# A change to a kernel

A Trainium2 kernel in Tile. Each change is traced through the code before it is run; then its result is given, and at the end why.

## The inputs

From the reference program:

~~~python
D_MODEL = 2048
BATCH = 1
SEQ = 128
DEPTH = 1
DEC_BATCH = 1
DEC_SEQ = 256
PAST_LEN = 128
GRID_W = 64
N_DIR = 2
A_W = D_MODEL // 2
B_W = D_MODEL - A_W
DK_A = 128
DV_A = 128
H_A = A_W // DV_A
DV_B = 256
DK_B = DV_B // 2
H_B = B_W // DV_B
CONV_W = 3
CHUNK = 64
FFN = 4 * D_MODEL
EPS = 1e-6
SPLIT_SIZES = (3 * A_W, A_W, N_DIR * H_A, N_DIR * H_A,
               H_B * DK_B, H_B * DK_B, B_W, B_W, N_DIR * H_B, N_DIR * H_B)
PROJ_W = sum(SPLIT_SIZES)
kernel_name = "hybrid_deltanet_mlstm_diffusion_step"
_drawn_inputs = setup_inputs
def setup_inputs(seed: int = 0) -> dict:
    key = jax.random.key(seed)
    ks = jax.random.split(key, 32)
    nrm = jax.random.normal
    d = D_MODEL
    dt = jnp.exp(jax.random.uniform(ks[17], (DEPTH, N_DIR, H_A), minval=np.log(1e-3), maxval=np.log(1e-1)))
    return {
        'x_prompt': nrm(ks[0], (BATCH, SEQ, d), jnp.float32),
        'x_sample': nrm(ks[1], (DEC_BATCH, DEC_SEQ, d), jnp.float32),
        'state_delta': 0.05 * nrm(ks[2], (DEC_BATCH, DEPTH, N_DIR, H_A, DK_A, DV_A), jnp.float32),
        'state_mlstm_C': 0.1 * nrm(ks[3], (DEC_BATCH, DEPTH, N_DIR, H_B, DK_B, DV_B), jnp.float32),
        'state_mlstm_n': 0.1 * nrm(ks[4], (DEC_BATCH, DEPTH, N_DIR, H_B, DK_B), jnp.float32),
        'state_mlstm_m': 0.5 * nrm(ks[5], (DEC_BATCH, DEPTH, N_DIR, H_B), jnp.float32),
        'c': nrm(ks[6], (DEC_BATCH, d), jnp.float32),
        'c_ctx': nrm(ks[7], (d,), jnp.float32),
        'w_ada': 0.5 * d ** -0.5 * nrm(ks[8], (DEPTH, d, 6 * d), jnp.float32),
        'b_ada': 0.01 * nrm(ks[9], (DEPTH, 6 * d), jnp.float32),
        'norm_mix_pre': 1.0 + 0.05 * nrm(ks[10], (DEPTH, d), jnp.float32),
        'norm_mix_post': 1.0 + 0.05 * nrm(ks[11], (DEPTH, d), jnp.float32),
        'norm_ffn_pre': 1.0 + 0.05 * nrm(ks[12], (DEPTH, d), jnp.float32),
        'norm_ffn_post': 1.0 + 0.05 * nrm(ks[13], (DEPTH, d), jnp.float32),
        'w_in': d ** -0.5 * nrm(ks[14], (DEPTH, d, PROJ_W), jnp.float32),
        'conv_w': CONV_W ** -0.5 * nrm(ks[15], (DEPTH, 3 * A_W, CONV_W), jnp.float32),
        'a_log': jnp.log(jax.random.uniform(ks[16], (DEPTH, N_DIR, H_A), minval=1.0, maxval=16.0)),
        'dt_bias': dt + jnp.log(-jnp.expm1(-dt)),
        'norm_a': 1.0 + 0.05 * nrm(ks[18], (DEPTH, DV_A), jnp.float32),
        'mlstm_ibias': -1.0 + 0.1 * nrm(ks[19], (DEPTH, N_DIR, H_B), jnp.float32),
        'mlstm_fbias': jax.random.uniform(ks[20], (DEPTH, N_DIR, H_B), minval=3.0, maxval=6.0),
        'norm_b': 1.0 + 0.05 * nrm(ks[21], (DEPTH, DV_B), jnp.float32),
        'w_out': d ** -0.5 * nrm(ks[22], (DEPTH, d, d), jnp.float32),
        'w_ffn1': d ** -0.5 * nrm(ks[23], (DEPTH, d, FFN), jnp.float32),
        'w_ffn2': FFN ** -0.5 * nrm(ks[24], (DEPTH, FFN, d), jnp.float32),
    }
def setup_inputs(seed=0):
    import zlib
    import numpy as np
    out = dict(_drawn_inputs(seed))
    spreads = {}
    factors = {'state_delta': 3.509,
     'state_mlstm_C': 8.0,
     'state_mlstm_n': 8.0,
     'state_mlstm_m': 8.0,
     'norm_mix_post': 3.918,
     'norm_ffn_pre': 3.9,
     'norm_ffn_post': 3.881,
     'norm_a': 5.056,
     'norm_b': 6.202}
    for name, (base, spread) in spreads.items():
        noise = np.random.default_rng([zlib.crc32(name.encode()), seed]).standard_normal(out[name].shape)
        drawn = base * np.exp(spread * noise) if base else spread * noise
        out[name] = __import__('jax').numpy.asarray(drawn.astype(out[name].dtype))
    for name, factor in factors.items():
        out[name] = (out[name] * factor).astype(out[name].dtype)
    return out
~~~

## The kernel

This version passes the check below. Parts that the changes do not touch are left out, as marked.

~~~python
import math
from contextlib import ExitStack
from types import SimpleNamespace
import numpy as np
import concourse.bacc as bacc
import concourse.bass as bass
import concourse.tile as tile
from concourse import mybir
from concourse.bass_utils import run_bass_kernel_spmd
# ... lines 10 to 15 stand in the diff
PSUM = bass.MemoryType.PSUM
DRAM = bass.MemoryType.DRAM
P = 128
D = 2048
NK = D // P
NT = 3
TOK = NT * P
HA = 8
HB = 4
DVB = 256
# ... lines 26 to 30 left out
C_Q, C_K, C_V, C_AG = 0, 1024, 2048, 3072
# ... lines 32 to 34 left out
TSEL = ((0, 0, 128), (1, 128, 384))
def setup(S):
    nc, tc, A = S.nc, S.tc, S.A
# ... lines 38 to 52 stand in the diff
    nc.vector.memset(c.ones, 1.0)
    zer = tp.tile([P, P], F32, name="zer")
    nc.vector.memset(zer, 0.0)
    c.tri, c.mneg = [], []
    for d in range(2):
# ... lines 58 to 61 left out
        c.tri.append(t)
        m = cp.tile([P, P], F32, name=f"mneg{d}")
        nc.gpsimd.affine_select(out=m, in_=zer, compare_op=ALU.is_ge, fill=NEG, base=0,
                                pattern=[[sgn, P]], channel_multiplier=-sgn)
# ... lines 66 to 71 stand in the diff
    ps = S.pm.tile([P, 512], F32, tag="m", name="ps_c")
    crs = tp.tile([32, P], F32, name="crs")
    nc.scalar.activation(crs, crow, AF.Silu)
    nc.tensor.transpose(ps[:, 0:32], crs, c.ident[0:32, 0:32])
    c.scz = cp.tile([P, NK, 32], F32, name="scz")
# ... lines 77 to 79 left out
    ps = S.pm.tile([P, 512], F32, tag="m", name="ps_p")
# ... lines 81 to 87 left out
def setup2(S):
    nc, A, c, cp = S.nc, S.A, S.c, S.cp
    c.cw = cp.tile([P, 24, 3], F32, name="cw")
    nc.scalar.dma_start(c.cw, A.conv_w[0].rearrange("(b p) j -> p b j", p=P))
    c.na = cp.tile([P, 1], F32, name="na")
# ... lines 93 to 110 left out
def ada_steps(S, sec, c0, n=512):
    nc, c = S.nc, S.c
    ps = S.pa.tile([P, 512], F32, tag="a", name="ps_ada")
    kn = 1024 // n
    for kc in range(NK // kn):
        raw = S.wp.tile([P, kn, n], F32, tag="raw", name="raw_ada", bufs=S.nraw)
        nc.sync.dma_start(raw, S.A.w_ada[0, kc * kn * P:(kc + 1) * kn * P, sec * D + c0:sec * D + c0 + n]
                          .rearrange("(k p) n -> p k n", p=P))
        for kk in range(kn):
# ... lines 120 to 129 left out
    ps = S.pa.tile([P, 512], F32, tag="a", name="ps_col")
    for i in range(m):
        nc.tensor.matmul(ps[:, 2 * i:2 * i + 2], lhsT=row[:, P * i:P * i + P], rhs=c.sel, start=True, stop=True)
    pv = ps[:, 0:2 * m].rearrange("p (k v) -> p k v", v=2)
# ... lines 134 to 138 left out
        tmp = S.wk.tile([P, m, 2], F32, tag="adatmp", name="adatmp")
        nc.vector.tensor_tensor(tmp, pv, bias, op=ALU.add)
        post = c.pcol[:, P + 16 * (sec // 3) + k0:][:, 0:m].unsqueeze(2).to_broadcast([P, m, 2])
        nc.vector.tensor_tensor(c.gcol[sec // 3][:, :, k0:k0 + m].rearrange("p v k -> p k v"), tmp, post, op=ALU.mult)
    else:
        tmp = S.wk.tile([P, m, 2], F32, tag="adatmp", name="adatmp")
        nc.vector.tensor_tensor(tmp, pv, bias, op=ALU.add)
# ... lines 146 to 148 left out
def fill(S, n=None):
    if n is None:
        S.credit += S.rate
        n = int(S.credit)
        S.credit -= n
    while n > 0 and S.todo:
        try:
            next(S.todo[0])
            n -= 1
# ... lines 158 to 163 stand in the diff
    gate_rows(S, i)
    yield
def gate_rows(S, i):
    nc, c = S.nc, S.c
    ps = S.pa.tile([P, 512], F32, tag="a", name="ps_gr")
# ... lines 169 to 177 left out
    nc.gpsimd.tensor_tensor(r, v, S.c.nhalf.to_broadcast([P, n]), op=ALU.pow)
    return r
def build_hT(S, xs, kt, which, diag=None):
    nc, c = S.nc, S.c
    ps = S.pm.tile([P, 512], F32, tag="m", name="ps_hT")
# ... lines 183 to 192 left out
    hi, lo = S.hT(kt)
    nc.scalar.copy(hi, h)
    nc.vector.tensor_tensor(lo, h, hi.bitcast(F32), op=ALU.subtract)
def diag_of(S, r, t):
    d = S.wk.tile([P, P], F32, tag="diag", name="diag", bufs=3)
    S.nc.vector.tensor_scalar(d, S.c.ident, r, None, op0=ALU.mult)
    return d
def alloc_act(S):
    hh = [[S.hp.tile([P, 8, TOK], F32R, tag=f"h{a}{b}", name=f"h{a}{b}") for b in range(2)] for a in range(2)]
    return lambda kt: (hh[kt // 8][0][:, kt % 8, :], hh[kt // 8][1][:, kt % 8, :])
def wchunk(S, srcs):
    nc = S.nc
    raw = S.wp.tile([P, 2, 512], F32, tag="raw", name="raw", bufs=S.nraw)
    o = 0
    for ap in srcs:
        n = ap.shape[1]
        nc.sync.dma_start(raw[:, :, o:o + n], ap.rearrange("(k p) n -> p k n", p=P))
        o += n
# ... lines 211 to 217 stand in the diff
    ns = 4 if fm else 3
    psum = psum or (lambda s: S.pg.tile([P, 512], F32, tag="g", name="ps_g"))
    ps = [None] * ns
    for i, kp in enumerate(kps):
        hi, lo = wchunk(S, wsrc(kp))
        for s in range(ns):
            if ps[s] is None:
                ps[s] = psum(s)
            for kk in range(2):
                ah, al = act(2 * kp + kk)
                st = i == 0 and kk == 0
                sp = i == len(kps) - 1 and kk == 1
                if fm:
                    w = slice(s * P, s * P + P)
                    o = ps[s][:, 0:TOK]
                    nc.tensor.matmul(o, lhsT=hi[:, kk, w], rhs=al, start=st, stop=False)
                    nc.tensor.matmul(o, lhsT=hi[:, kk, w], rhs=ah, start=False, stop=False)
                    nc.tensor.matmul(o, lhsT=lo[:, kk, w], rhs=ah, start=False, stop=sp)
                else:
                    w = slice(s * P, s * P + P)
                    o = ps[s]
                    nc.tensor.matmul(o, lhsT=al[:, w], rhs=hi[:, kk, :], start=st, stop=False)
                    nc.tensor.matmul(o, lhsT=ah[:, w], rhs=hi[:, kk, :], start=False, stop=False)
                    nc.tensor.matmul(o, lhsT=ah[:, w], rhs=lo[:, kk, :], start=False, stop=sp)
            if i == len(kps) - 1:
                evac(s, ps[s])
        fill(S)
def wcols(w, c0, n=512):
    return lambda kp: [w[kp * 256:(kp + 1) * 256, c0:c0 + n]]
def phase1(S):
    nc, tc, A, c = S.nc, S.tc, S.A, S.c
    S.hT = alloc_act(S)
    S.bqk = [S.mp.tile([P, 2, TOK], F32, tag=f"bqk{h}", name=f"bqk{h}") for h in range(HB)]
    S.vaug = [S.mp.tile([P, HB, DVB + 1], F32, tag=f"vaug{t}", name=f"vaug{t}") for t in range(NT)]
    with tc.tile_pool(name="p1", bufs=1, reuse_waits="tile") as p1:
# ... lines 253 to 259 left out
        for t in range(NT):
            junk = p1.tile([P, D], F32, tag="junk", name="junk", bufs=1)
# ... lines 262 to 266 left out
        w_in = A.w_in[0]
        NP = 8
        S.todo = [ada_steps(S, sec, 256 * p, 256) for p in range(NP) for sec in range(2)]
        S.rate = 2.0
        for p in range(NP):
            if p == 0:
# ... lines 273 to 280 stand in the diff
                else:
                    nc.vector.tensor_tensor(dst, src, dst, op=ALU.add)
# ... lines 283 to 288 left out
            kps = (p,)
            ps = S.pm.tile([P, 512], F32, tag="m", name="ps_gates")
            for kk in range(2):
                ah, al = S.hT(2 * p + kk)
# ... lines 293 to 314 left out
GW = 96
def setup3(S, p1):
    nc, A = S.nc, S.A
# ... lines 318 to 321 left out
    hi = p1.tile([P, NK, GW], F32R, name="wgh")
    nc.scalar.copy(hi, w)
    lo = p1.tile([P, NK, GW], F32R, name="wgl")
    nc.vector.tensor_tensor(lo, w, hi.bitcast(F32), op=ALU.subtract)
    return hi, lo
def gates_cols(S, gT):
    nc = S.nc
    ps = S.pm.tile([P, 512], F32, tag="m", name="ps_gc")
    for t in range(NT):
        nc.tensor.transpose(ps[:, 48 * t:48 * t + 48], gT[0:48, t * P:(t + 1) * P], S.c.ident[0:48, 0:48])
# ... lines 332 to 337 stand in the diff
    T = lambda n, name: gp.tile([P, NT, n], F32, name=name)
    X = lambda n, name: S.ga.tile([P, NT, n], F32, name=name)
    z = X(24, "gz")
    bc = lambda ap, n: ap.unsqueeze(1).to_broadcast([P, NT, n])
    nc.vector.tensor_tensor(z[:, :, 0:16], gt[:, :, 0:16], bc(c.gbias[:, 0:16], 16), op=ALU.add)
# ... lines 343 to 361 left out
    G.beta = T(16, "beta")
    nc.vector.tensor_scalar(nb, nb, 1.0, None, op0=ALU.add)
    nc.vector.reciprocal(G.beta, nb)
    G.g = T(16, "gg")
    nc.vector.scalar_tensor_tensor(G.g, in0=l[:, :, 0:16], scalar=-1.0, in1=bc(ea, 16), op0=ALU.mult, op1=ALU.mult)
# ... lines 367 to 370 left out
    ps = S.pm.tile([P, 512], F32, tag="m", name="ps_cum")
# ... lines 372 to 383 left out
    G.gc, gl = T(16, "gcum"), X(16, "gtot")
    nc.vector.tensor_copy(G.gc, ps[:, 0:48].rearrange("p (t n) -> p t n", t=NT))
    nc.vector.tensor_copy(gl, ps[:, 48:96].rearrange("p (t n) -> p t n", t=NT))
    B = X(8, "bcum")
    nc.vector.tensor_copy(B, ps[:, 96:120].rearrange("p (t n) -> p t n", t=NT))
    G.kdf, G.negc, G.egl = T(16, "kdf"), T(16, "negc"), T(16, "egl")
    nc.vector.tensor_tensor(G.kdf, gl, G.gc, op=ALU.subtract)
    nc.scalar.activation(G.kdf, G.kdf, AF.Exp)
# ... lines 392 to 397 stand in the diff
        nc.vector.tensor_tensor(G.apad[:, :, 32 * d:32 * d + 4], li[:, :, 4 * d:4 * d + 4], B[:, :, 4 * d:4 * d + 4],
                                op=ALU.subtract)
    ps = S.pm.tile([P, 512], F32, tag="m", name="ps_arow")
    for t in range(NT):
        nc.tensor.matmul(ps[0:64, t * P:(t + 1) * P], lhsT=G.apad[:, t, :], rhs=c.ident, start=True, stop=True)
    arow = S.ga.tile([64, TOK], F32, name="arow")
    nc.vector.tensor_copy(arow, ps[0:64, 0:TOK])
    mrow = S.ga.tile([64, TOK], F32, name="mrow")
    nc.vector.memset(mrow, 0.0)
    for d in range(2):
        for a, b in ((0, 128), (128, 384)):
            rows = slice(32 * d, 32 * d + 4)
            i, o = arow[rows, a:b], mrow[rows, a:b]
            if d == 1:
                i, o = i[:, ::-1], o[:, ::-1]
# ... lines 413 to 429 stand in the diff
        p = 127 if d == 0 else 0
        nc.sync.dma_start(S.O.m[0, 0, d:d + 1, :], mtp[p:p + 1, 4 * d:4 * d + 4])
    G.emt = X(8, "emt")
    nc.vector.tensor_scalar(mt, mt, 85.0, None, op0=ALU.min)
    nc.scalar.activation(G.emt, mt, AF.Exp)
def mlstm_head(S, h):
    nc, c, G, wk = S.nc, S.c, S.G, S.ml
    qT, kT = S.bqk[h][:, 0, :], S.bqk[h][:, 1, :]
# ... lines 438 to 446 left out
    kn = wk.tile([P, P], F32, tag="kn", name="kn")
# ... lines 448 to 453 left out
    hs = [S.yB[t][:, h * DVB:(h + 1) * DVB] for t in range(NT)]
    for d in range(2):
# ... lines 456 to 463 stand in the diff
        for blk, jt, it, mask in ((0, 0, 0, c.mneg[d]), (1, 1, 1, c.mneg[d]), (3, 2, 2, c.mneg[d])):
            nc.vector.scalar_tensor_tensor(E[:, blk, :], in0=pb[:, it * P:(it + 1) * P], scalar=a[jt], in1=mask,
                                           op0=ALU.add, op1=ALU.min)
        nc.vector.tensor_scalar(E[:, 2, :], pb[:, i * P:(i + 1) * P], a[j], 0.0, op0=ALU.add, op1=ALU.min)
# ... lines 468 to 483 left out
        nc.vector.tensor_scalar(ks, kn, ksc, None, op0=ALU.mult)
# ... lines 485 to 511 left out
    for t in range(NT):
        junk = wk.tile([P, DVB], F32, tag="mjunk", name="mjunk")
        nc.scalar.activation(junk, hs[t], AF.Square, accum_out=ss[:, t:t + 1])
# ... lines 515 to 518 left out
        nc.vector.scalar_tensor_tensor(hs[t], in0=hs[t], scalar=r[:, t:t + 1], in1=gb[:, t, :],
                                       op0=ALU.mult, op1=ALU.mult)
def split_T(S, tiles, ncol, dst):
    nc, c = S.nc, S.c
    ps = S.pm.tile([P, 512], F32, tag="m", name="ps_yT")
    for t in range(NT):
        nc.tensor.transpose(ps[:, t * P:(t + 1) * P], tiles[t], c.ident)
    hi, lo = dst
    nc.scalar.activation(hi, ps[:, 0:TOK], AF.Copy, scale=ncol)
    nc.vector.scalar_tensor_tensor(lo, in0=ps[:, 0:TOK], scalar=ncol, in1=hi.bitcast(F32),
                                   op0=ALU.mult, op1=ALU.subtract)
# ... lines 530 to 536 stand in the diff
    nc.vector.scalar_tensor_tensor(tv[:, :, 1:64], in0=pv[:, :, 0:63], scalar=w(0), in1=tv[:, :, 1:64],
                                   op0=ALU.mult, op1=ALU.add)
    nc.vector.scalar_tensor_tensor(tv[:, :, 0:63], in0=pv[:, :, 1:64], scalar=w(2), in1=tv[:, :, 0:63],
                                   op0=ALU.mult, op1=ALU.add)
    nc.vector.scalar_tensor_tensor(tmp[:, 64:65], in0=ps[:, 63:64], scalar=w(0), in1=tmp[:, 64:65],
                                   op0=ALU.mult, op1=ALU.add)
    nc.vector.scalar_tensor_tensor(tmp[:, 63:64], in0=ps[:, 64:65], scalar=w(2), in1=tmp[:, 63:64],
                                   op0=ALU.mult, op1=ALU.add)
    nc.scalar.activation(dst, tmp, AF.Silu)
def delta_static(S):
    nc, dl = S.nc, S.dl
    S.Tm = [dl.tile([P, 6, P], F32, name=f"Tm{d}", bufs=1) for d in range(2)]
    S.Nc = dl.tile([P, 6, 64], F32, name="Nc", bufs=1)
    S.tA = dl.tile([P, 13, 32], F32, name="tA", bufs=1)
    S.X = dl.tile([NI, 32, 32], F32, name="X", bufs=1)
    for t in S.Tm + [S.Nc, S.tA]:
        nc.gpsimd.memset(t, 0.0)
NI = 52
# ... lines 555 to 562 left out
def delta_qk(S, q):
    w_in = S.A.w_in[0]
    sl = S.de.tile([P, 4, TOK], F32, tag="slq", name="slq", bufs=2)
    gemm(S, True, lambda kp: [w_in[kp * 256:(kp + 1) * 256, o + 256 * q:o + 256 * q + 256] for o in (C_Q, C_K)],
         range(8), S.hT, lambda s, ps: conv_silu(S, ps, 8 * (s // 2) + 2 * q + s % 2, sl[:, s, :]))
    return sl
def delta_v(S, q):
    sl = [S.de.tile([P, 2, TOK], F32, tag="slv", name="slv", bufs=2) for _ in range(2)]
    gemm(S, True, wcols(S.A.w_in[0], C_V + 256 * q), range(8), S.hT,
         lambda s, ps: conv_silu(S, ps, 16 + 2 * q + s, sl[s // 2][:, s % 2, :]))
    return sl
def delta_quarter(S, q, sqk, sv):
    Q = SimpleNamespace()
    Q.qT = [sqk[:, h, :] for h in range(2)]
    Q.kT = [sqk[:, 2 + h, :] for h in range(2)]
    Q.col = lambda g, d, t, h: g[:, t, 8 * d + 2 * q + h:8 * d + 2 * q + h + 1]
    Q.pt = lambda nm: S.pm.tile([P, 512], F32, tag="m", name=nm)
    with S.tc.high_priority(HP):
        delta_prep(S, Q, q, sqk, sv)
        delta_sub(S, Q)
# ... lines 583 to 590 stand in the diff
    nc, c, G, dl = S.nc, S.c, S.G, S.dl
# ... lines 592 to 598 stand in the diff
                             start=True, stop=True)
    ss = dl.tile([P, 12], F32, tag="ss", name="ss")
    nc.vector.tensor_scalar(ss, ps[:, 0:12], EPS, None, op0=ALU.add)
    pw = dl.tile([P, 12], F32, tag="pw", name="pw")
    nc.gpsimd.tensor_tensor(pw, ss, c.nhalf.to_broadcast([P, 12]), op=ALU.pow)
    nc.vector.tensor_scalar(S.rq[:, 2 * q:2 * q + 2, :], pw[:, 0:6].rearrange("p (h t) -> p h t", h=2), DKS, None,
                            op0=ALU.mult)
    nk = dl.tile([P, 6], F32, tag="nk", name="nk")
# ... lines 607 to 615 left out
    at = [[None, None] for _ in range(2)]
    qe = [[None, None] for _ in range(2)]
    for h in range(2):
        pG, pP = pt("ps_G"), pt("ps_P")
        for t in range(NT):
            tt = slice(t * P, (t + 1) * P)
            nc.tensor.matmul(pG[:, tt], lhsT=kT[h][:, tt], rhs=kT[h][:, tt], start=True, stop=True)
# ... lines 623 to 637 stand in the diff
                                               scalar=wn[:, d, h, t:t + 1], in1=DT[:, t, :], op0=ALU.mult, op1=ALU.mult)
            at[h][d] = S.da.tile([P, NT, P], F32, tag="at", name="at", bufs=8)
            nc.vector.tensor_tensor(at[h][d], pP[:, 0:TOK].rearrange("p (t n) -> p t n", t=NT), DT, op=ALU.mult)
            qe[h][d] = dl.tile([P, 2 * P], F32, tag="qe", name="qe", bufs=8)
            nc.vector.tensor_tensor(qe[h][d], qT[h][:, P:TOK], eg, op=ALU.mult)
    Q.w, Q.Am, Q.at, Q.qe, Q.nk, Q.sv = w, Am, at, qe, nk, sv
def delta_sub(S, Q):
    nc, dl, Am = S.nc, S.dl, Q.Am
    dA, dX = [S.dr.tile([LAY], F32, tag=f"dA{i}", name=f"dA{i}") for i in range(2)]
    tA, X = S.tA, S.X
# ... lines 648 to 653 left out
    tmp = dl.tile([NI, 256], F32, tag="Xt", name="Xt", bufs=1)
# ... lines 655 to 662 left out
    Q.dX = dX
def delta_levels(S, Q):
    nc, dl, Am, pt, dX = S.nc, S.dl, Q.Am, Q.pt, Q.dX
    Tm, Nc = S.Tm, S.Nc
# ... lines 667 to 675 left out
    sl = lambda o, n=32: slice(o, o + n)
    v6 = lambda ps, n: ps[:, 0:6 * n].rearrange("p (u c) -> p u c", u=6)
    pw_ = pt("ps_w32")
    W = v6(pw_, 32)
    for u in range(6):
        for p in range(2):
# ... lines 682 to 688 stand in the diff
    for u in range(6):
        for p in range(2):
            lo, hi = sl(64 * p), sl(64 * p + 32)
            nc.tensor.matmul(T32[lo, u, :], lhsT=Ws[hi, u, :], rhs=Tm[0][hi, u, hi], start=True, stop=True)
# ... lines 693 to 696 left out
    for p in range(2):
        lo, hi = sl(64 * p), sl(64 * p + 32)
# ... lines 699 to 702 left out
    lo, hi = sl(0, 64), sl(64, 64)
# ... lines 704 to 709 left out
    T = v6(pt("ps_t64"), 64)
    for u in range(6):
        nc.tensor.matmul(T[lo, u, :], lhsT=W64[hi, u, :], rhs=Tm[0][hi, u, hi], start=True, stop=True)
# ... lines 713 to 783 stand in the diff
    f = S.da.tile([P, 2, NT], F32, tag="f", name="f")
    nc.vector.tensor_tensor(f, rv, rv, op=ALU.mult)
    nc.vector.tensor_tensor(f, f, S.ssA[:, 2 * q:2 * q + 2, :], op=ALU.mult)
    r = rstd_of(S, f.rearrange("p h t -> p (h t)"), 6, 1.0 / P, "rd")
    nc.vector.tensor_tensor(S.fA[:, 2 * q:2 * q + 2, :], r.rearrange("p (h t) -> p h t", h=2), rv, op=ALU.mult)
def ag_block(S, n):
    nc, c = S.nc, S.c
    ga = [None] * NT
    def evac(s, ps):
        ga[s] = S.da.tile([P, 512], F32, tag="ga", name="ga", bufs=3)
        nc.scalar.activation(ga[s], ps, AF.Silu)
    gemm(S, False, wcols(S.A.w_in[0], C_AG + 512 * n), range(8), S.hT, evac)
    return ga
def yA_finish(S, n, ga):
    nc, c = S.nc, S.c
    for i in range(4):
# ... lines 800 to 812 stand in the diff
    xr = [mp.tile([P, D], F32, tag=f"y2_{t}", name=f"xr{t}") for t in range(NT)]
    for t in range(NT):
        nc.sync.dma_start(xr[t], A.x_prompt[0] if t == 0 else A.x_sample[0, (t - 1) * P:t * P])
    ss = mp.tile([P, NT, 4], F32, name="ssm")
    def evac(s, ps, n):
        cs = slice(n * 512, n * 512 + 512)
        junk = mp.tile([P, 512], F32, tag="fj", name="midj", bufs=2)
        nc.scalar.activation(junk, ps, AF.Square, accum_out=ss[:, s, n:n + 1])
        nc.vector.tensor_tensor(S.x1[s][:, cs], ps, gp1[min(s, 1)][:, cs], op=ALU.mult)
# ... lines 822 to 827 stand in the diff
    for t in range(NT):
        s1 = S.wk.tile([P, 1], F32, tag="s1", name="s1")
        nc.vector.tensor_reduce(s1, ss[:, t, :], op=ALU.add, axis=AX.X)
# ... lines 831 to 849 left out
    nc, tc, A, c = S.nc, S.tc, S.A, S.c
# ... lines 851 to 858 left out
        hi = fp.tile([P, 8, TOK], F32R, tag="ah", name="ah", bufs=2)
        lo = fp.tile([P, 8, TOK], F32R, tag="al", name="al", bufs=2)
# ... lines 861 to 892 left out
                g = fp.tile([P, D], F32, tag=("ah", "al")[v], name=f"gp2_{v}", bufs=2)
# ... lines 894 to 897 left out
def final(S, y2, ss):
    nc, A, c = S.nc, S.A, S.c
    for t in range(NT):
# ... lines 901 to 904 left out
        for k in range(2):
            cs = slice(k * 1024, (k + 1) * 1024)
            nc.vector.scalar_tensor_tensor(y2[t][:, cs], in0=y2[t][:, cs], scalar=r, in1=S.x1[t][:, cs],
                                           op0=ALU.mult, op1=ALU.add)
            nc.sync.dma_start(dst[:, cs], y2[t][:, cs])
# ... lines 910 to 916 stand in the diff
        S.hp = ent(tc.tile_pool(name="hp", bufs=1))
        S.wp = ent(tc.tile_pool(name="wp", bufs=2))
        S.wk = ent(tc.tile_pool(name="wk", bufs=2))
        S.dr = ent(tc.tile_pool(name="dr", bufs=2, space=DRAM))
        S.drp = ent(tc.tile_pool(name="drp", bufs=1, space=DRAM))
        S.pg = ent(tc.tile_pool(name="pg", bufs=4, space=PSUM))
        S.pm = ent(tc.tile_pool(name="pm", bufs=3, space=PSUM))
        S.pa = ent(tc.tile_pool(name="pa", bufs=1, space=PSUM))
        S.gpd = [S.drp.tile([2, D], F32, name=f"gpd{i}") for i in range(2)]
        S.gbd = [S.drp.tile([P, 1024], F32, name=f"gbd{t}") for t in range(NT)]
        with ExitStack() as mx:
            S.gp = sub(mx, "gp")
            S.yB = [S.gp.tile([P, 1024], F32, name=f"yB{t}") for t in range(NT)]
            S.rq, S.ssA, S.fA = [S.gp.tile([P, 8, NT], F32, name=n) for n in ("rq", "ssA", "fA")]
            with ExitStack() as ms:
                S.mp = sub(ms, "mp")
                S.ga = sub(ms, "ga")
                with tc.tile_pool(name="tp", bufs=1, reuse_waits="tile") as S.tp:
# ... lines 935 to 937 left out
                for h in range(HB):
                    mlstm_head(S, h)
# ... lines 940 to 946 stand in the diff
            S.todo.insert(4, gate_step(S, 0))
# ... lines 948 to 954 stand in the diff
            sq1 = delta_qk(S, 1)
            nxt = delta_quarter(S, 1, sq1, v01[1])
            rest()
            sq2 = delta_qk(S, 2)
            v23 = delta_v(S, 2)
            rest, nxt = nxt, delta_quarter(S, 2, sq2, v23[0])
            rest()
            sq3 = delta_qk(S, 3)
            rest, nxt = nxt, delta_quarter(S, 3, sq3, v23[1])
            rest()
            g0 = ag_block(S, 0)
            nxt()
            g1 = ag_block(S, 1)
            yy = [[S.hp.tile([P, 8, TOK], F32R, tag=f"h{a}{b}", name=f"y{a}{b}") for b in range(2)] for a in range(2)]
            S.yT = lambda kt: [yy[1 - kt // 8][b][:, kt % 8, :] for b in range(2)]
            for k in range(8):
                split_T(S, [S.yB[t][:, k * P:(k + 1) * P] for t in range(NT)], S.c.nb[:, k % 2:k % 2 + 1], S.yT(8 + k))
# ... lines 972 to 978 stand in the diff
NAMES = ("x_prompt", "x_sample", "state_delta", "state_mlstm_C", "state_mlstm_n", "state_mlstm_m", "c", "c_ctx",
         "w_ada", "b_ada", "norm_mix_pre", "norm_mix_post", "norm_ffn_pre", "norm_ffn_post", "w_in", "conv_w",
         "a_log", "dt_bias", "norm_a", "mlstm_ibias", "mlstm_fbias", "norm_b", "w_out", "w_ffn1", "w_ffn2")
OUTS = (("yp", (1, P, D)), ("ys", (1, 2 * P, D)), ("delta", (1, 1, 2, HA, P, P)), ("C", (1, 1, 2, HB, P, DVB)),
        ("n", (1, 1, 2, HB, P)), ("m", (1, 1, 2, HB)))
def kernel(**inputs):
    nc = bacc.Bacc("TRN2", target_bir_lowering=False, num_devices=1, dynamic_dma_scratch_size=DMA_SCRATCH)
    arrays = {n: np.ascontiguousarray(inputs[n]) for n in NAMES}
    A = SimpleNamespace(**{n: nc.dram_tensor(n, arrays[n].shape, F32, kind="ExternalInput").ap() for n in NAMES})
    O = SimpleNamespace(**{n: nc.dram_tensor("out_" + n, s, F32, kind="ExternalOutput").ap() for n, s in OUTS})
# ... lines 989 to 993 left out
~~~

## The check

Each version is built for the chip and then run in the instruction-level simulator with its race detector on. The run must end, and the outputs must be finite and agree with the reference within bounds. A version can fail by a data race, a semaphore race, a deadlock, NaN or inf, wrong values, a read of memory that it has not written, or a refusal by the build. The simulator fills memory that was never written with NaN and refuses most reads of bytes that still belong to an earlier tile. Tile gives a tile its slot at its first write; tiles of one tag take their slots in the order in which the code first writes them, while other ready work may be reordered; a deadlock over slots is found when the kernel is built.

## Change 1, to the kernel above

~~~diff
--- before.py
+++ after.py
@@ -10,6 +10,7 @@
 from concourse.masks import make_identity
 F32 = mybir.dt.float32
 F32R = mybir.dt.float32r
+BF16 = mybir.dt.bfloat16
 ALU = mybir.AluOpType
 AF = mybir.ActivationFunctionType
 AX = mybir.AxisListType
@@ -38,15 +39,15 @@
     cp, tp = S.cp, S.tp
     c = S.c = SimpleNamespace()
     crow = tp.tile([32, P], F32, name="crow")
-    nc.sync.dma_start(crow[0:16], A.c_ctx.rearrange("(k p) -> k p", p=P))
-    nc.sync.dma_start(crow[16:32], A.c[0].rearrange("(k p) -> k p", p=P))
+    nc.scalar.dma_start(crow[0:16], A.c_ctx.rearrange("(k p) -> k p", p=P))
+    nc.scalar.dma_start(crow[16:32], A.c[0].rearrange("(k p) -> k p", p=P))
     prow = tp.tile([P, P], F32, name="prow")
-    nc.sync.dma_start(prow[0:96], A.b_ada[0].rearrange("(k p) -> k p", p=P))
-    nc.sync.dma_start(prow[96:112], A.norm_mix_pre[0].rearrange("(k p) -> k p", p=P))
-    nc.sync.dma_start(prow[112:128], A.norm_ffn_pre[0].rearrange("(k p) -> k p", p=P))
+    nc.scalar.dma_start(prow[0:96], A.b_ada[0].rearrange("(k p) -> k p", p=P))
+    nc.scalar.dma_start(prow[96:112], A.norm_mix_pre[0].rearrange("(k p) -> k p", p=P))
+    nc.scalar.dma_start(prow[112:128], A.norm_ffn_pre[0].rearrange("(k p) -> k p", p=P))
     prow2 = tp.tile([32, P], F32, name="prow2")
-    nc.sync.dma_start(prow2[0:16], A.norm_mix_post[0].rearrange("(k p) -> k p", p=P))
-    nc.sync.dma_start(prow2[16:32], A.norm_ffn_post[0].rearrange("(k p) -> k p", p=P))
+    nc.scalar.dma_start(prow2[0:16], A.norm_mix_post[0].rearrange("(k p) -> k p", p=P))
+    nc.scalar.dma_start(prow2[16:32], A.norm_ffn_post[0].rearrange("(k p) -> k p", p=P))
     c.ident = cp.tile([P, P], F32, name="ident")
     make_identity(nc, c.ident)
     c.ones = cp.tile([P, P], F32, name="ones")
@@ -66,6 +67,10 @@
         c.mneg.append(m)
     c.nhalf = cp.tile([P, 1], F32, name="nhalf")
     nc.vector.memset(c.nhalf, -0.5)
+    oh = tp.tile([P, 16], F32, name="oh")
+    nc.vector.tensor_reduce(oh, c.ident.rearrange("p (j r) -> p r j", r=32)[:, 0:16, :], op=ALU.add, axis=AX.X)
+    c.oh = cp.tile([P, 16], BF16, name="ohb")
+    nc.vector.tensor_copy(c.oh, oh)
     c.sel = cp.tile([P, 2], F32, name="sel")
     nc.vector.tensor_reduce(c.sel, c.ident.rearrange("p (j r) -> p r j", r=32)[:, 0:2, :],
                             op=ALU.add, axis=AX.X)
@@ -158,6 +163,9 @@
         except StopIteration:
             S.todo.pop(0)
             n -= 1
+def drain(S, left):
+    while len(S.todo) > left:
+        fill(S, 1)
 def ada_later(S, sec):
     S.todo.extend(ada_steps(S, sec, 512 * i) for i in range(4))
 def gate_step(S, i):
@@ -211,7 +219,7 @@
     hi = S.wp.tile([P, 2, 512], F32R, tag="whi", name="whi")
     nc.scalar.copy(hi, raw)
     lo = S.wp.tile([P, 2, 512], F32R, tag="wlo", name="wlo")
-    S.lo_eng.tensor_tensor(lo, raw, hi.bitcast(F32), op=ALU.subtract)
+    nc.vector.tensor_tensor(lo, raw, hi.bitcast(F32), op=ALU.subtract)
     return hi, lo
 def gemm(S, fm, wsrc, kps, act, evac, psum=None):
     nc = S.nc
@@ -273,8 +281,7 @@
                 fill(S, 12)
                 setup2(S)
             else:
-                while len(S.todo) > 2 * (NP - 1 - p):
-                    fill(S, 1)
+                drain(S, 2 * (NP - 1 - p))
             def acc(dst, src):
                 if p == 0:
                     nc.scalar.copy(dst, src)
@@ -332,6 +339,25 @@
     gt = S.ga.tile([P, NT, 48], F32, name="gt")
     nc.vector.tensor_copy(gt, ps[:, 0:144].rearrange("p (t n) -> p t n", t=NT))
     return gt
+def rows3(S, nat, n, name):
+    nc = S.nc
+    pad = S.ga.tile([P, NT, 80], F32, name=name + "p")
+    nc.vector.memset(pad, 0.0)
+    rest = nat
+    for i in range(3):
+        b = S.ga.tile([P, NT, n], BF16, tag="r3b", name="r3b")
+        nc.vector.tensor_copy(b, rest)
+        nc.vector.tensor_copy(pad[:, :, 32 * i:32 * i + n], b)
+        if i < 2:
+            nxt = S.ga.tile([P, NT, n], F32, tag="r3r", name="r3r", bufs=2)
+            nc.vector.tensor_tensor(nxt, rest, pad[:, :, 32 * i:32 * i + n], op=ALU.subtract)
+            rest = nxt
+    ps = S.pm.tile([P, 512], F32, tag="m", name="ps_r3")
+    for t in range(NT):
+        nc.tensor.transpose(ps[0:80, t * P:(t + 1) * P], pad[:, t, :], S.c.ident)
+    return ps[0:80, 0:TOK]
+def spread(S, ps, rows, r):
+    S.nc.tensor.matmul(ps, lhsT=S.c.oh[0:80, r:r + 1].to_broadcast([80, P]), rhs=rows, start=True, stop=True)
 def gates(S, gt):
     nc, c, gp = S.nc, S.c, S.gp
     G = S.G = SimpleNamespace()
@@ -392,6 +418,8 @@
     nc.scalar.activation(G.negc, G.gc, AF.Exp)
     nc.vector.tensor_scalar(G.negc, G.negc, -1.0, None, op0=ALU.mult)
     nc.scalar.activation(G.egl, gl, AF.Exp)
+    G.gcr = gp.tile([80, TOK], BF16, name="gcr")
+    nc.vector.tensor_copy(G.gcr, rows3(S, G.gc, 16, "gcr"))
     G.apad = S.ga.tile([P, NT, 64], F32, name="apad")
     nc.vector.memset(G.apad, 0.0)
     for d in range(2):
@@ -413,17 +441,17 @@
             nc.vector.tensor_tensor_scan(o, i, i, initial=NEG, op0=ALU.max, op1=ALU.max)
             m0 = 0.0 if a == 0 else c.m0row[rows]
             nc.vector.tensor_scalar(o, o, m0, None, op0=ALU.max)
-    G.nmrow = S.ga.tile([64, TOK], F32, name="nmrow")
-    nc.vector.tensor_scalar(G.nmrow, mrow, -1.0, None, op0=ALU.mult)
     ps = S.pm.tile([P, 512], F32, tag="m", name="ps_mcol")
     for t in range(NT):
-        nc.tensor.matmul(ps[:, 64 * t:64 * t + 64], lhsT=G.nmrow[:, t * P:(t + 1) * P], rhs=c.ident[0:64, 0:64],
+        nc.tensor.matmul(ps[:, 64 * t:64 * t + 64], lhsT=mrow[:, t * P:(t + 1) * P], rhs=c.ident[0:64, 0:64],
                          start=True, stop=True)
     pv = ps[:, 0:192].rearrange("p (t n) -> p t n", t=NT)
-    mt = X(8, "mt")
+    nM, mt = X(8, "nM"), X(8, "mt")
     for d in range(2):
-        nc.vector.tensor_tensor(mt[:, :, 4 * d:4 * d + 4], pv[:, :, 32 * d:32 * d + 4], B[:, :, 4 * d:4 * d + 4],
-                                op=ALU.subtract)
+        nc.vector.tensor_scalar(nM[:, :, 4 * d:4 * d + 4], pv[:, :, 32 * d:32 * d + 4], -1.0, None, op0=ALU.mult)
+    nc.vector.tensor_tensor(mt, nM, B, op=ALU.subtract)
+    G.nmr = S.ga.tile([80, TOK], BF16, name="nmr")
+    nc.vector.tensor_copy(G.nmr, rows3(S, nM, 8, "nmr"))
     mtp = S.ga.tile([P, 8], F32, name="mtp")
     nc.vector.tensor_scalar(mtp, mt[:, 0, :], -1.0, None, op0=ALU.mult)
     for d in range(2):
@@ -456,8 +484,7 @@
         col = 32 * d + h
         dh = 4 * d + h
         pb = S.pm.tile([P, 512], F32, tag="m", name="ps_nm")
-        nc.tensor.matmul(pb[:, 0:TOK], lhsT=c.ident[0:64, col:col + 1].to_broadcast([64, P]), rhs=G.nmrow,
-                         start=True, stop=True)
+        spread(S, pb[:, 0:TOK], G.nmr, dh)
         E = wk.tile([P, 4, P], F32, tag="E", name="E")
         a = [G.apad[:, t, col:col + 1] for t in range(NT)]
         j, i = (1, 2) if d == 0 else (2, 1)
@@ -530,7 +557,7 @@
 def conv_silu(S, ps, blk, dst):
     nc, c = S.nc, S.c
     w = lambda j: c.cw[:, blk, j:j + 1]
-    tmp = S.de.tile([P, TOK], F32, tag="cv", name="cv", bufs=3)
+    tmp = S.de.tile([P, TOK], F32, tag="cv", name="cv", bufs=2)
     nc.scalar.activation(tmp, ps[:, 0:TOK], AF.Copy, scale=w(1))
     pv = ps[:, 0:TOK].rearrange("p (s n) -> p s n", n=64)
     tv = tmp.rearrange("p (s n) -> p s n", n=64)
@@ -583,8 +610,7 @@
     def rest():
         with S.tc.high_priority(HP):
             delta_levels(S, Q)
-            for h in range(2):
-                delta_scan(S, Q, q, h)
+            delta_scan(S, Q, q)
             delta_norm(S, q)
     return rest
 def delta_prep(S, Q, q, sqk, sv):
@@ -592,7 +618,7 @@
     qT, kT, col, pt = Q.qT, Q.kT, Q.col, Q.pt
     ps = pt("ps_ss")
     for i in range(4):
-        sq = S.de.tile([P, TOK], F32, tag="cv", name="sq", bufs=3)
+        sq = S.de.tile([P, TOK], F32, tag="cv", name="sq", bufs=2)
         nc.scalar.activation(sq, sqk[:, i, :], AF.Square)
         for t in range(NT):
             nc.tensor.matmul(ps[:, 3 * i + t:3 * i + t + 1], lhsT=sq[:, t * P:(t + 1) * P], rhs=c.ones[:, 0:1],
@@ -623,15 +649,13 @@
             nc.tensor.matmul(pP[:, tt], lhsT=kT[h][:, tt], rhs=qT[h][:, tt], start=True, stop=True)
         for d in range(2):
             pb = pt("ps_bc")
-            for t in range(NT):
-                nc.tensor.matmul(pb[:, t * P:(t + 1) * P], lhsT=col(G.g, d, t, h).to_broadcast([P, P]), rhs=c.tri[d],
-                                 start=True, stop=True)
+            spread(S, pb[:, 0:TOK], G.gcr, 8 * d + 2 * q + h)
             DT = dl.tile([P, NT, P], F32, tag="DT", name="DT", bufs=2)
             for t in range(NT):
                 nc.vector.scalar_tensor_tensor(DT[:, t, :], in0=pb[:, t * P:(t + 1) * P], scalar=col(G.gc, d, t, h),
                                                in1=c.mneg[d], op0=ALU.subtract, op1=ALU.min)
             nc.scalar.activation(DT, DT, AF.Exp)
-            eg = dl.tile([P, 2 * P], F32, tag="eg", name="eg")
+            eg = dl.tile([P, 2 * P], F32, tag="eg", name="eg", bufs=1)
             nc.scalar.activation(eg, pb[:, P:TOK], AF.Exp)
             for t in range(NT):
                 nc.vector.scalar_tensor_tensor(Am[d][:, 3 * h + t, :], in0=pG[:, t * P:(t + 1) * P],
@@ -682,7 +706,7 @@
             lo, hi = sl(64 * p), sl(64 * p + 32)
             nc.tensor.matmul(W[hi, u, :], lhsT=Am[0][lo, u, hi], rhs=Nd[0][lo, u, :], start=True, stop=True)
             nc.tensor.matmul(W[lo, u, :], lhsT=Am[1][hi, u, lo], rhs=Nd[1][hi, u, :], start=True, stop=True)
-    Ws = dl.tile([P, 6, 32], F32, tag="Ws", name="Ws")
+    Ws = dl.tile([P, 6, 32], F32, tag="Ws", name="Ws", bufs=1)
     nc.vector.tensor_copy(Ws, W)
     pT, pN = pt("ps_t32"), pt("ps_n32")
     T32, N32 = v6(pT, 32), v6(pN, 32)
@@ -713,71 +737,89 @@
         nc.tensor.matmul(T[hi, u, :], lhsT=W64[lo, u, :], rhs=Tm[1][lo, u, lo], start=True, stop=True)
     nc.vector.tensor_copy(Tm[0][lo, :, hi], T[lo])
     nc.scalar.copy(Tm[1][hi, :, lo], T[hi])
-def delta_scan(S, Q, q, h):
+def delta_scan(S, Q, q):
     nc, c, G = S.nc, S.c, S.G
     kT, col, pt, w, at, qe, nk, sv = Q.kT, Q.col, Q.pt, Q.w, Q.at, Q.qe, Q.nk, Q.sv
-    kd = [[None] * NT, [None] * NT]
-    pv, pk = pt("ps_v"), pt("ps_k")
-    for t in range(NT):
-        tt = slice(t * P, (t + 1) * P)
-        nc.tensor.transpose(pv[:, tt], sv[:, h, tt], c.ident)
-        nc.tensor.transpose(pk[:, tt], kT[h][:, tt], c.ident)
-    vn = S.da.tile([P, NT, P], F32, tag="vn", name="vn", bufs=2)
-    nc.vector.tensor_tensor(vn, pv[:, 0:TOK].rearrange("p (t n) -> p t n", t=NT),
-                            nk[:, 3 * h:3 * h + 3].unsqueeze(2).to_broadcast([P, NT, P]), op=ALU.mult)
-    for d in range(2):
-        for t in (0, 1 + d):
-            k = S.da.tile([P, P], F32, tag="kd", name="kd", bufs=8)
-            nc.scalar.activation(k, pk[:, t * P:(t + 1) * P], AF.Copy, scale=col(G.kdf, d, t, h))
-            kd[d][t] = k
-    hh = 2 * q + h
-    S0 = [S.da.tile([P, P], F32, tag="S0", name="S0", bufs=4) for _ in range(2)]
-    for d in range(2):
-        nc.sync.dma_start(S0[d], S.A.state_delta[0, 0, d, hh])
-    vv = [[None] * NT, [None] * NT]
-    Sin = [[None] * NT, [None] * NT]
+    chains = [(d, h) for d in range(2) for h in range(2)]
+    vn, kd, S0 = [], {}, {}
+    for h in range(2):
+        pv, pk = pt("ps_v"), pt("ps_k")
+        for t in range(NT):
+            tt = slice(t * P, (t + 1) * P)
+            nc.tensor.transpose(pv[:, tt], sv[:, h, tt], c.ident)
+            nc.tensor.transpose(pk[:, tt], kT[h][:, tt], c.ident)
+        v = S.da.tile([P, NT, P], F32, tag="vn", name="vn", bufs=2)
+        nc.vector.tensor_tensor(v, pv[:, 0:TOK].rearrange("p (t n) -> p t n", t=NT),
+                                nk[:, 3 * h:3 * h + 3].unsqueeze(2).to_broadcast([P, NT, P]), op=ALU.mult)
+        vn.append(v)
+        for d in range(2):
+            for t in (0, 1 + d):
+                kd[d, h, t] = S.da.tile([P, P], F32, tag="kd", name="kd", bufs=8)
+                nc.scalar.activation(kd[d, h, t], pk[:, t * P:(t + 1) * P], AF.Copy, scale=col(G.kdf, d, t, h))
+            S0[d, h] = S.da.tile([P, P], F32, tag="S0", name="S0", bufs=4)
+            nc.sync.dma_start(S0[d, h], S.A.state_delta[0, 0, d, 2 * q + h])
+    vv, Sin = {}, {}
     for step in range(3):
-        for d in range(2):
-            t = (0, 1 + d, 2 - d)[step]
-            tt = slice(t * P, (t + 1) * P)
-            if step == 0:
-                r = vn[:, t, :]
+        tof = lambda d: (0, 1 + d, 2 - d)[step]
+        r = {}
+        if step == 0:
+            for d, h in chains:
+                r[d, h] = vn[h][:, 0, :]
+        else:
+            if step == 1:
+                Sin.update({(d, h, tof(d)): S0[d, h] for d, h in chains})
+            pk = pt("ps_ks")
+            for i, (d, h) in enumerate(chains):
+                t = tof(d)
+                nc.tensor.matmul(pk[:, i * P:(i + 1) * P], lhsT=kT[h][:, t * P:(t + 1) * P], rhs=Sin[d, h, t],
+                                 start=True, stop=True)
+            for i, (d, h) in enumerate(chains):
+                t = tof(d)
+                r[d, h] = S.da.tile([P, P], F32, tag="r", name="r", bufs=4)
+                nc.vector.scalar_tensor_tensor(r[d, h], in0=pk[:, i * P:(i + 1) * P], scalar=col(G.negc, d, t, h),
+                                               in1=vn[h][:, t, :], op0=ALU.mult, op1=ALU.add)
+        pz = pt("ps_z")
+        for i, (d, h) in enumerate(chains):
+            nc.tensor.matmul(pz[:, i * P:(i + 1) * P], lhsT=S.Tm[d][:, 3 * h + tof(d), :], rhs=r[d, h],
+                             start=True, stop=True)
+        for i, (d, h) in enumerate(chains):
+            t = tof(d)
+            v = vv[d, h, t] = S.da.tile([P, P], F32, tag="vv", name="vv", bufs=12)
+            if i % 2:
+                nc.vector.tensor_scalar(v, pz[:, i * P:(i + 1) * P], w[:, d, h, t:t + 1], None, op0=ALU.mult)
             else:
-                if step == 1:
-                    Sin[d][t] = S0[d]
-                pk = pt("ps_ks")
-                nc.tensor.matmul(pk[:, 0:P], lhsT=kT[h][:, tt], rhs=Sin[d][t], start=True, stop=True)
-                r = S.da.tile([P, P], F32, tag="r", name="r")
-                nc.vector.scalar_tensor_tensor(r, in0=pk[:, 0:P], scalar=col(G.negc, d, t, h), in1=vn[:, t, :],
-                                               op0=ALU.mult, op1=ALU.add)
-            pz = pt("ps_z")
-            nc.tensor.matmul(pz[:, 0:P], lhsT=S.Tm[d][:, 3 * h + t, :], rhs=r, start=True, stop=True)
-            v = S.da.tile([P, P], F32, tag="vv", name="vv", bufs=6)
-            nc.scalar.activation(v, pz[:, 0:P], AF.Copy, scale=w[:, d, h, t:t + 1])
-            vv[d][t] = v
-            if step < 2:
-                pS = pt("ps_S")
-                nc.tensor.matmul(pS[:, 0:P], lhsT=kd[d][t], rhs=v, start=True, stop=True)
+                nc.scalar.activation(v, pz[:, i * P:(i + 1) * P], AF.Copy, scale=w[:, d, h, t:t + 1])
+        if step < 2:
+            pS = pt("ps_S")
+            for i, (d, h) in enumerate(chains):
+                t = tof(d)
+                nc.tensor.matmul(pS[:, i * P:(i + 1) * P], lhsT=kd[d, h, t], rhs=vv[d, h, t], start=True, stop=True)
+            for i, (d, h) in enumerate(chains):
+                t = tof(d)
                 Sn = S.da.tile([P, P], F32, tag="Sn", name="Sn", bufs=4)
                 if step == 0:
-                    nc.scalar.copy(Sn, pS[:, 0:P])
-                    nc.sync.dma_start(S.O.delta[0, 0, d, hh], Sn)
+                    nc.scalar.copy(Sn, pS[:, i * P:(i + 1) * P])
+                    nc.sync.dma_start(S.O.delta[0, 0, d, 2 * q + h], Sn)
                 else:
-                    nc.vector.scalar_tensor_tensor(Sn, in0=S0[d], scalar=col(G.egl, d, t, h), in1=pS[:, 0:P],
-                                                   op0=ALU.mult, op1=ALU.add)
-                    Sin[d][2 - d] = Sn
-    for t in range(NT):
+                    nc.vector.scalar_tensor_tensor(Sn, in0=S0[d, h], scalar=col(G.egl, d, t, h),
+                                                   in1=pS[:, i * P:(i + 1) * P], op0=ALU.mult, op1=ALU.add)
+                    Sin[d, h, 2 - d] = Sn
+    for h in range(2):
+        hh = 2 * q + h
         po = pt("ps_o")
-        ops = []
-        for d in range(2):
-            if t > 0:
-                ops.append((qe[h][d][:, (t - 1) * P:t * P], Sin[d][t]))
-            ops.append((at[h][d][:, t, :], vv[d][t]))
-        for n, (l, r) in enumerate(ops):
-            nc.tensor.matmul(po[:, 0:P], lhsT=l, rhs=r, start=n == 0, stop=n == len(ops) - 1)
-        nc.vector.tensor_copy(S.yA[t][:, hh * P:(hh + 1) * P], po[:, 0:P])
-        junk = S.da.tile([P, P], F32, tag="ojunk", name="ojunk")
-        nc.scalar.activation(junk, po[:, 0:P], AF.Square, accum_out=S.ssA[:, hh, t:t + 1])
+        for t in range(NT):
+            ops = []
+            for d in range(2):
+                if t > 0:
+                    ops.append((qe[h][d][:, (t - 1) * P:t * P], Sin[d, h, t]))
+                ops.append((at[h][d][:, t, :], vv[d, h, t]))
+            for n, (l, x) in enumerate(ops):
+                nc.tensor.matmul(po[:, t * P:(t + 1) * P], lhsT=l, rhs=x, start=n == 0, stop=n == len(ops) - 1)
+        pv = po[:, 0:TOK].rearrange("p (t n) -> p t n", t=NT)
+        nc.vector.tensor_copy(S.yA[:, :, hh * P:(hh + 1) * P], pv)
+        for t in range(NT):
+            junk = S.da.tile([P, P], F32, tag="ojunk", name="ojunk", bufs=1)
+            nc.scalar.activation(junk, pv[:, t, :], AF.Square, accum_out=S.ssA[:, hh, t:t + 1])
 def delta_norm(S, q):
     nc = S.nc
     rv = S.rq[:, 2 * q:2 * q + 2, :]
@@ -800,13 +842,14 @@
         h = 4 * n + i
         hs = slice(h * P, (h + 1) * P)
         for t in range(NT):
-            nc.vector.scalar_tensor_tensor(S.yA[t][:, hs], in0=S.yA[t][:, hs], scalar=S.fA[:, h, t:t + 1],
+            nc.vector.scalar_tensor_tensor(S.yA[:, t, hs], in0=S.yA[:, t, hs], scalar=S.fA[:, h, t:t + 1],
                                            in1=ga[t][:, i * P:(i + 1) * P], op0=ALU.mult, op1=ALU.mult)
-        split_T(S, [S.yA[t][:, hs] for t in range(NT)], c.na, S.yT(h))
+        split_T(S, [S.yA[:, t, hs] for t in range(NT)], c.na, S.yT(h))
 def mid(S):
     nc, tc, A, c = S.nc, S.tc, S.A, S.c
     S.x1 = [S.fp.tile([P, D], F32, name=f"x1_{t}") for t in range(NT)]
     mp = S.fp
+    drain(S, 13)
     gp1 = [mp.tile([P, D], F32, tag=("ah", "al")[v], name=f"gp1_{v}", bufs=2) for v in range(2)]
     for v in range(2):
         nc.sync.dma_start(gp1[v], S.gpd[0][v].partition_broadcast(P))
@@ -822,6 +865,7 @@
     kps = [4, 5, 6, 7, 0, 1, 2, 3]
     for n in range(4):
         gemm(S, False, wcols(A.w_out[0], n * 512), kps, S.yT, lambda s, ps, n=n: evac(s, ps, n))
+    drain(S, 5)
     S.hT = alloc_act(S)
     ss2 = mp.tile([P, NT, 2], F32, name="ss2")
     diag, r2 = [], []
@@ -910,7 +954,7 @@
 def body(tc, A, O):
     with ExitStack() as ctx:
         nc = tc.nc
-        S = SimpleNamespace(nc=nc, tc=tc, A=A, O=O, todo=[], credit=0.0, rate=1.7, nraw=4, lo_eng=nc.vector)
+        S = SimpleNamespace(nc=nc, tc=tc, A=A, O=O, todo=[], credit=0.0, rate=1.7, nraw=4)
         ent = ctx.enter_context
         sub = lambda st, nm, bufs=1: st.enter_context(tc.tile_pool(name=nm, bufs=bufs, reuse_waits="tile"))
         S.cp = ent(tc.tile_pool(name="cp", bufs=1))
@@ -940,7 +984,7 @@
             S.da = sub(mx, "da", 2)
             S.dl = sub(mx, "dl", 2)
             S.de = sub(mx, "de", 2)
-            S.yA = [S.da.tile([P, 1024], F32, name=f"yA{t}", bufs=1) for t in range(NT)]
+            S.yA = S.da.tile([P, NT, 1024], F32, name="yA", bufs=1)
             delta_static(S)
             for sec in (2, 3, 4):
                 ada_later(S, sec)
@@ -948,7 +992,6 @@
             ada_later(S, 5)
             S.todo.append(gate_step(S, 1))
             S.rate = 1.35
-            S.lo_eng = nc.gpsimd
             sq0 = delta_qk(S, 0)
             v01 = delta_v(S, 0)
             rest = delta_quarter(S, 0, sq0, v01[0])
@@ -972,7 +1015,6 @@
             yA_finish(S, 0, g0)
             yA_finish(S, 1, g1)
         S.fp = ent(tc.tile_pool(name="fp", bufs=1, reuse_waits="tile"))
-        S.lo_eng = nc.vector
         mid(S)
         y2, ss = ffn(S)
         final(S, y2, ss)
~~~

### Trace

1. The diff, hunk by hunk.
- `BF16` defined.
- `setup`: seven DMAs into `crow`, `prow`, `prow2` move from the sync queue to the scalar queue.
- New `oh` [128,16] fp32 and `c.oh` bf16.
- New `drain`.
- `wchunk`: `lo` always on VectorE; `lo_eng` removed in three later hunks.
- `phase1`: the while loop becomes `drain`.
- New `rows3` (tags `r3b`, `r3r` in `S.ga`, PSUM tag `m`) and `spread`.
- `G.gcr` [80,384] bf16 in `gp`.
- `nmrow` removed; `nM`, `G.nmr` added.
- `mlstm_head`: `pb` filled by `spread`.
- Tag `cv`: bufs 3 to 2, both places.
- `delta_prep`: `pb` by `spread`; `eg` bufs 1. `Ws` bufs 1.
- `delta_scan`: both heads together; `r` 4, `vv` 12, `ojunk` 1; `pk`, `pz`, `pS` hold four column blocks, `po` three.
- `yA` becomes one [128,3,1024] tile.
- `mid`: `drain(S, 13)`, `drain(S, 5)`.

2. DMA queue move. The copies are plain fp32 to fp32, legal from ACT. The later `activation(crs, crow, AF.Silu)` reads `crow`, a pool tile, so Tile places the completion wait for it.

3. `oh`. `ident.rearrange("p (j r) -> p r j", r=32)[:, 0:16, :]` summed over j gives `oh[p,r] = 1` when p mod 32 = r. Within `[0:80]` column r has ones at partitions r, 32+r, 64+r, all below 80 for r ≤ 15. Values 0 and 1 are exact in bf16.

4. `rows3` values. `pad` is zeroed. Trip 0: `b` = bf16(nat), copied to columns 0:n, `nxt` = remainder. Trip 1: columns 32:32+n. Trip 2: 64:64+n, ending at 80 for n=16. Three bf16 pieces carry about 24 mantissa bits, and each piece is bf16-exact, so the copy into `gcr` loses nothing. The transpose takes [128,80] to `ps[0:80, 128t:128t+128]`, fp32 output, 384 columns written and 384 read. Each transpose is a single write; nothing accumulates.

5. `rows3` slots. Can `r3b` with one slot block? `b` of trip i is read only by the copy into `pad`, written next in the code. `r3r` has two slots: trip 1 reads slot 0 while writing slot 1. In the second call the first `nxt` waits on slot 0, whose reader already ran. Shapes n=16 and n=8 share a tag sized to the larger. The pads are named `gcrp` and `nmrp`, separate tags.

6. `spread`. Both operands are bf16 in SBUF, partitions 0:80, output [128,384] fp32 in one bank, `start=True, stop=True`. The stride-0 stationary operand spans 128 columns. Output `pb[m,n]` = sum of three pieces = `gc[n, r]`. The removed matmul gave the sum over k of `g[k]·tri[d][k,n]`, which `DT` compares with `col(G.gc, ...)`, so the two are the same cumulative sum as used. The `ps_cum` matmuls are left out. `col` indexes `8*d + 2*q + h`, equal to r; q=3, d=1, h=1 gives 15. Whether the builder's low-precision check covers these first bf16 matmuls, the Trainium skill does not say; it states fp32 accumulation into PSUM, and `pb` is F32.

7. `nM`, `mt`. Old: `pv` = −m, `mt` = −m − B. New: `pv` = m, `nM` = −m, `mt = nM − B`, the same value. `nM` column 4d+h comes from `pv` column 32d+h, both halves written over d=0,1; `spread` reads `dh = 4*d + h`. `mrow` is memset, and the used rows are clamped by `max` with `m0`, so finite values reach bf16. With three `m` slots, `ps_mcol` is released after the `nM` writes. Other readers of `G.nmrow` could only lie in lines left out. `gcr` lives in `gp`, which outlasts `ms`; `nmr` is read only inside `ms`.

8. Reduced bufs. `cv`: `tmp` ends at the Silu, `sq` at its three matmuls; each reader follows directly in code and needs no third slot. `eg` is read only by the `qe` product in the same trip; `qe` has 8 slots. Two quarters in flight hold 2×4 = 8, unchanged. `Ws` is read by the T32 matmuls within `delta_levels`; quarters are already serialised through `Tm`. `ojunk` is write-only.

9. `delta_scan` slot counts for one quarter. `vn`: 2 of 2. `kd`: 2 heads × 2 d × 2 t = 8 of 8. `S0`: 4 of 4. `vv`: 3 steps × 4 = 12 of 12, all read in the final loop. `r`: 4 at step 1, released by the `pz` matmuls, 4 more at step 2. `Sn`: 8 tiles on 4 slots. Does that lock? Step 0 tiles are read only by the output DMA, so step 1 tiles wait on those DMAs alone. The next quarter's tiles wait on readers written earlier in the code. PSUM `m`: `pv`, `pk` for h=0 take two slots, h=1 `pv` the third, h=1 `pk` waits for the `vn` product or the `kd` activations of h=0, which have slots. Each `pk`, `pz`, `pS`, `po` is evacuated into a tile with a slot available.

10. Chain values. Step 0, t=0: r = `vn[h][:,0,:]`. Step 1: d=0 t=1, d=1 t=2, `Sin` = `S0`, `kd[d,h,1+d]` exists, `Sn` stored at t=2−d. Step 2: d=0 t=2, d=1 t=1, reads that `Sn`. `tof` is called within its step. In the final loop `Sin[d,h,t]` exists for t=1,2 for both d. Columns reach 4×128 = 512, one bank.

11. PSUM sharing. The Trainium skill, PSUM — Partial Sum Buffer, says a `first_mm` matmul clears the bits of the whole bank, not the data. In `po` group t ends before group t+1 starts, and that page states matmuls start and complete in program order, so finished sums stay. These are writes to one tile in code order. `pz` is read alternately by ScalarE and VectorE, and `po` by both: same-bank pairs within one tile, which Tile serialises. All these matmuls use the full 128 rows, so no row-tile pair arises.

12. `yA`. The copy writes `[:, :, 128hh:128hh+128]` from [128,3,128]; q=0..3, h=0..1 cover 1024 columns before `yA_finish` reads.

13. `drain`. `todo` = 12 ada steps, gate 0 inserted at index 4, 4 more, gate 1: 18 entries. Leaving 13 means section 2 and `gate_step(S, 0)` have run before `gpd[0]` is read. Leaving 5 means sections 3 and 4 ran before the second `build_hT`. Each `fill(S, 1)` advances or pops, so the loop ends.

14. Space per partition. `gp` +768 B, `cp` +32 B. `ga`: pads 1920, `r3b` 96, `r3r` 384, `nmr` 768, `nM` 96, less `nmrow` 1536: about +1.7 KiB. Delta phase: `vv` +3072, `r` +1024, `ojunk` −512, `cv` −1536, `eg` −1024, `Ws` −768: +256 B. Growth is small; the totals cannot be formed.

15. Weighing. No printed line shows a race, slot cycle, unwritten read or changed value. The riskiest new access is `spread` reading `G.gcr[0:80]`; `nc.vector.memset(pad, 0.0)` with the 80-row transposes fills every row it reads. The open risks are a build refusal of the bf16 operands or of space. A pass is forecast.

Verdict before the run: it passes the check (chance of passing: 66 in 100).

### Result

The version deadlocked.

~~~text
DeadlockException: Deadlock detected!
Tile S0_6702 (needed by I-6703, InstDMACopy from kernel.py::760) is waiting for a slot of tag 'S0' (without tag= or offset=, a tile's tag is its name) of pool 'da' (bufs=4); all of that tag's slots are held by S0_5880, S0_5886, S0_5902, S0_5908.
Tile sq_5556 (needed by I-5557, InstActivation from kernel.py::622) is waiting for a slot of tag 'cv' of pool 'de' (bufs=2); all of that tag's slots are held by cv_5527, cv_5540.
Tile slv_5233 (needed by I-5533, InstActivation from kernel.py::572) is waiting for a slot of tag 'slv' (without tag= or offset=, a tile's tag is its name) of pool 'de' (bufs=2); all of that tag's slots are held by slv_3562, slv_5232.
Tile ps_g_6877 (needed by I-6878, InstMatmult from kernel.py::247) is waiting for a slot of tag 'g' of pool 'pg' (bufs=4); all of that tag's slots are held by ps_g_6057, ps_g_6064, ps_g_6071, ps_g_6078.
Tile whi_6939 (needed by I-6940, InstTensorCopy from kernel.py::220) is waiting for a slot of tag 'whi' (without tag= or offset=, a tile's tag is its name) of pool 'wp' (bufs=2); all of that tag's slots are held by whi_6873, whi_6911.
Tile raw_ada_7049 (needed by I-7050, InstDMACopy from kernel.py::122) is waiting for a slot of tag 'raw' of pool 'wp' (bufs=4); all of that tag's slots are held by raw_6937, raw_6965, raw_6997, raw_7025.
If the tiles on a line above must be live at the same time, raise bufs= for their tag or give some of them another tag.
  line 1031, in kernel: with tile.TileContext(nc, schedule_with_timeline_sim=False) as tc:
~~~

## Trying a fix

`slv_5233` is the second `delta_v(S, 2)` tile; its two slots are held by `slv_5232` and `slv_3562`, quarter 1's values, which quarter 1's `delta_scan` reads in a `rest()` written later. So `cv_5527` and `cv_5540`, the last two `conv_silu` temporaries, cannot reach their Silu and hold both `cv` slots. `sq_5556` of quarter 2's `delta_prep` needs one; its matmuls fill `ps_ss`, whose tag `m` comes before quarter 1's scan tiles in first-write order. The circle closes. Cutting `cv` from 3 to 2 set it off: a third slot let `sq` pass. The `S0`, `g`, `whi` and `raw` lines likely follow from it. A repair can give `sq` a slot apart from blocked conversions. Tag `DT` has equal-sized tiles, all released within `delta_prep` or `delta_levels`, and costs no space; a third `cv` slot costs 1536 bytes.

~~~diff
--- before.py
+++ after.py
@@ -619,5 +619,5 @@
     ps = pt("ps_ss")
     for i in range(4):
-        sq = S.de.tile([P, TOK], F32, tag="cv", name="sq", bufs=2)
+        sq = dl.tile([P, TOK], F32, tag="DT", name="sq", bufs=2)
         nc.scalar.activation(sq, sqk[:, i, :], AF.Square)
         for t in range(NT):
~~~

`sq` now waits only for tiles of tag `DT` whose readers stand earlier in the code, so `delta_prep` of quarter 2 finishes and quarter 1's scan frees `slv_3562`. The two stuck `cv` tiles then drain before `delta_qk(S, 3)` needs them. Both tile shapes take 1536 bytes, so space does not grow. Left open are the space total of the change, the bf16 operands and numbers that no run has reached yet. Chance of passing: 82 in 100.

The patched version passed the check.

The run confirms that moving `sq` off `cv` ends the deadlock and that the whole of the change then passes; the patched version was not run on a chip. It does not test the order through tag `m` or the likely link to the other tags. The patch cures the fault: `sq` no longer needs a slot that a stuck conversion holds. `slv` still has two slots where three of its tiles are wanted at once, so `slv_5233` still waits for quarter 1's scan, but that scan can now run.

## Why change 1 failed

The rule that decides the case is that a scratch tile is released only when its last reader has run, and a reader whose output has no slot cannot run. Together with first writes in code order for each tag, this can make a tile wait for code written after it, which in turn waits for that tile. Before the change, the third `cv` slot left one free beside the two stuck conversions, and `sq` could pass through it.

On a chip. The build stops while the instructions are being ordered, so no program exists and nothing reaches a chip.

The trace in hindsight. Step 8 went wrong: "`tmp` ends at the Silu, `sq` at its three matmuls; each reader follows directly in code and needs no third slot." It assumed that the Silu could run, without asking whether its destination had a slot.

The printed code shows it. `delta_v` passes `sl[s // 2][:, s % 2, :]` as `dst`, and each call makes two tiles of `slv`, a tag with two slots in all. In `body`, `rest, nxt = nxt, delta_quarter(S, 2, sq2, v23[0])` writes quarter 2's prep before quarter 1's `rest()`. No step counted `slv` or ran that call sequence by hand. Doing so gives two stuck `tmp` tiles plus one `sq`: three tiles on two `cv` slots. The patched version keeps `cv` at two and gives `sq` its slot elsewhere.

Step 9 counted `m` slots within one quarter, not their write order across quarters. Step 15 then found no slot cycle in the printed lines, although they hold one. The counts in steps 13 and 14 recount correctly. The trace named no second fault, and the patched version's run showed none.

To carry over. When a change lowers `bufs` on a scratch tag, check for each reader of those tiles whether its output tile can get a slot at that point in the caller's sequence. Count scratch tiles stuck behind such a wait, plus those needed before the releasing code runs.
